# A change to a kernel

A Trainium2 kernel in Tile. Each change is traced through the code before it is run; then its result is given, and at the end why.

## The inputs

From the reference program:

~~~python
D_MODEL = 1024
BATCH = 1
SEQ = 256
DEPTH = 1
HEAD_DIM = 64
A_HEADS = 6
IDX_HEADS = 8
IDX_DIM = 64
A_TOPK_MAX = 256
A_Q_BLOCK = 128
B_SLOTS = 4
B_PATTERNS = ((128, 1), (512, 4), (2048, 16))
B_GROUPS = 3
B_PAD = 2048
B_Q_BLOCK = 64
C_HEADS = 6
C_BLOCK = 256
C_TOPK = 3
C_Q_CHUNK = 32
N_BUCKETS = 32
MAX_DISTANCE = 2048
N_BIAS_HEADS = A_HEADS + B_GROUPS * B_SLOTS + C_HEADS
D_FF = 4 * D_MODEL
PLE_DIM = 256
N_BRANCH = 3
ALPHA = (2 * DEPTH) ** 0.25
BETA = (8 * DEPTH) ** -0.25
LN_EPS = 1e-5
NEG = -1e30
IN_WIDTHS = (
    A_HEADS * HEAD_DIM, HEAD_DIM, HEAD_DIM,
    IDX_HEADS * IDX_DIM, IDX_DIM, IDX_HEADS,
    B_GROUPS * B_SLOTS * HEAD_DIM, B_SLOTS * HEAD_DIM, B_SLOTS * HEAD_DIM,
    C_HEADS * HEAD_DIM, C_HEADS * HEAD_DIM, C_HEADS * HEAD_DIM,
)
D_IN = sum(IN_WIDTHS)
SPLIT_POINTS = tuple(int(c) for c in np.cumsum(IN_WIDTHS)[:-1])
kernel_name = "hybrid_dsa_dilated_moba_deepnorm"
_drawn_inputs = setup_inputs
def setup_inputs(seed: int = 0) -> dict:
    key = jax.random.key(seed)
    ks = jax.random.split(key, 20)
    def nrm(k, shape, fan_in, gain=1.0):
        return jax.random.normal(k, shape, jnp.float32) * (gain * fan_in ** -0.5)
    def small(k, shape, s=0.02):
        return jax.random.normal(k, shape, jnp.float32) * s
    a_w = A_HEADS * HEAD_DIM
    b_w = B_SLOTS * HEAD_DIM
    c_w = C_HEADS * HEAD_DIM
    return {
        "x": jax.random.normal(ks[0], (BATCH, SEQ, D_MODEL), jnp.float32),
        "p": jax.random.normal(ks[1], (DEPTH, BATCH, SEQ, PLE_DIM), jnp.float32),
        "w_in": nrm(ks[2], (DEPTH, D_MODEL, D_IN), D_MODEL),
        "w_gate": nrm(ks[3], (DEPTH, D_MODEL, N_BRANCH * D_MODEL), D_MODEL),
        "w_br_a": nrm(ks[4], (DEPTH, a_w, D_MODEL), a_w, BETA),
        "w_br_b": nrm(ks[5], (DEPTH, b_w, D_MODEL), b_w, BETA),
        "w_br_c": nrm(ks[6], (DEPTH, c_w, D_MODEL), c_w, BETA),
        "w_out": nrm(ks[7], (DEPTH, D_MODEL, D_MODEL), D_MODEL, BETA),
        "ln1_g": 1.0 + small(ks[8], (DEPTH, D_MODEL)),
        "ln1_b": small(ks[9], (DEPTH, D_MODEL)),
        "w_up": nrm(ks[10], (DEPTH, D_MODEL, D_FF), D_MODEL, BETA),
        "w_down": nrm(ks[11], (DEPTH, D_FF, D_MODEL), D_FF, BETA),
        "w_ple_gate": nrm(ks[12], (DEPTH, D_MODEL, D_MODEL), D_MODEL),
        "w_ple": nrm(ks[13], (DEPTH, PLE_DIM, D_MODEL), PLE_DIM, BETA),
        "ln2_g": 1.0 + small(ks[14], (DEPTH, D_MODEL)),
        "ln2_b": small(ks[15], (DEPTH, D_MODEL)),
        "rel_bias": small(ks[16], (N_BUCKETS, N_BIAS_HEADS), 0.1),
    }
def setup_inputs(seed=0):
    import zlib
    import numpy as np
    out = dict(_drawn_inputs(seed))
    spreads = {}
    factors = {'ln1_g': 23.368,
     'ln1_b': 22.182,
     'ln2_g': 23.767,
     'ln2_b': 23.732,
     'rel_bias': 8.0,
     'p': 3.133,
     'w_ple_gate': 4.668,
     'w_ple': 3.118}
    for name, (base, spread) in spreads.items():
        noise = np.random.default_rng([zlib.crc32(name.encode()), seed]).standard_normal(out[name].shape)
        drawn = base * np.exp(spread * noise) if base else spread * noise
        out[name] = __import__('jax').numpy.asarray(drawn.astype(out[name].dtype))
    for name, factor in factors.items():
        out[name] = (out[name] * factor).astype(out[name].dtype)
    return out
~~~

## The kernel

This version passes the check below.

~~~python
import math
from contextlib import ExitStack
import numpy as np
import concourse.bass as bass
import concourse.tile as tile
from concourse import mybir
from concourse._compat import with_exitstack
F32 = mybir.dt.float32
F32R = mybir.dt.float32r
ALU = mybir.AluOpType
AF = mybir.ActivationFunctionType
AX = mybir.AxisListType
PSUM = bass.MemoryType.PSUM
DRAM = bass.MemoryType.DRAM
D = 1024
S = 256
KT = D // 128
DH = 64
N_BUCKETS = 32
MAX_DISTANCE = 2048
N_BIAS = 24
TOPK = 64
ALPHA = 2.0 ** 0.25
EPS = 1e-5
NEG = -1e30
GONE = -3e38
N_U = 384
AQ, AK, AV, IQ, IK, IW, BQ, BK, BV, CQ, CK, CV = (
    0, 384, 448, 512, 1024, 1088, 1096, 1864, 2120, 2376, 2760, 3144)
AHEAD = 4
FIRST = 4
DV = 640
EARLY = 6
TASKS = ("4 va 5 g 6 7 g 8 g g 9 g 10 11 g 12 g g vb g 13 14 g g 15 16 g g 17 18 g g "
         "19 g c 20 g c g c 21 g c g c g c g g g c c a a a a o o o o").split()
class Apart:
    def __init__(self, t, at):
        self.t, self.at = t, at
    def __getitem__(self, key):
        o = self.at[key[1].start // 128]
        return self.t[:, o:o + 128]
    def runs(self, a, b):
        i, end = a // 128, b // 128
        while i < end:
            j = i + 1
            while j < end and self.at[j] - self.at[j - 1] == self.at[i + 1] - self.at[i]:
                j += 1
            yield 128 * i, 128 * j
            i = j
    def view(self, a, b):
        i, n = a // 128, (b - a) // 128
        step = self.at[i + 1] - self.at[i] if n > 1 else 128
        t = self.t[:, self.at[i]:self.at[i] + n * step]
        return t.rearrange("p (k c) -> p k c", c=step)[:, :, 0:128]
def blocks(t, a, b):
    return (t.view(a, b) if isinstance(t, Apart) else
            t[:, a:b].rearrange("p (k c) -> p k c", c=128))
class Weights:
    def __init__(self, tc, raw, part):
        self.tc, self.nc = tc, tc.nc
        self.raw, self.part = raw, part
        self.units, self.done, self.parts, self.after = [], 0, {}, ()
        self.subs, self.copies, self.loads = [], [], []
    def add(self, src, n, hi=None, lo=None, stage=None, by="v", urgent=0, at=(0, 0)):
        i = len(self.units)
        self.units.append((src, n, hi, lo, stage, by, urgent, at))
        return i
    def _split(self, u):
        nc = self.nc
        src, n, hi, lo, r, by, _, at = self.units[u]
        if callable(src):
            r = src()
        elif r is None:
            r = self.raw.tile([128, 1024], F32, name="raw", tag="raw")[:, :n]
        if not callable(src):
            self.loads.append(nc.sync.dma_start(r, src).ins)
        if hi is None:
            hi = self.part.tile([128, 1088], F32R, name="whi", tag="whi")
            lo = self.part.tile([128, 1216], F32R, name="wlo", tag="wlo")
            hi, lo = (t[:, o:o + n] if isinstance(o, int) else Apart(t, o)
                      for t, o in zip((hi, lo), at))
        for a, b in hi.runs(0, n) if isinstance(hi, Apart) else ():
            i = nc.scalar.copy(blocks(hi, a, b), blocks(r, a, b))
        if not isinstance(hi, Apart):
            i = nc.scalar.copy(hi, r)
        self.copies.append(i.ins)
        if by == "d":
            nc.scalar.mul(lo, r, -1.0)
            self.subs.append(nc.gpsimd.dma_start(lo, r, accum_op=ALU.add).ins)
            self.parts[u] = (hi, lo)
            return
        c = n if by == "v" else by * n // 1024
        for e, c0, c1 in ((nc.vector, 0, c), (nc.gpsimd, c, n)):
            if not isinstance(lo, Apart):
                if c0 < c1:
                    x = slice(c0, c1)
                    i = e.tensor_tensor(lo[:, x], r[:, x], hi[:, x].bitcast(F32),
                                        op=ALU.subtract)
                continue
            for x in lo.runs(c0, c1):
                i = e.tensor_tensor(blocks(lo, *x), blocks(r, *x), blocks(hi, *x).bitcast(F32),
                                    op=ALU.subtract)
        self.subs.append(i.ins)
        self.parts[u] = (hi, lo)
    def get(self, i, ahead=AHEAD):
        while self.done <= min(i + ahead, len(self.units) - 1):
            with ExitStack() as held:
                held.enter_context(self.tc.high_priority(offset=self.units[self.done][6]))
                ins = self.after
                if self.units[self.done][2] is not None:
                    ins = (*ins, self.copies[-1], self.subs[-1])
                for x in ins:
                    held.enter_context(self.tc.issue_after(x))
                self._split(self.done)
            self.done += 1
        return self.parts.pop(i)
@with_exitstack
def hybrid_layer(ctx: ExitStack, tc: tile.TileContext, x0, xn, pT, wqk, wva, wvb, wg, wbc, wba,
                 wout, wup, wdn, wpg, wple, lnrow, rel, gone, out):
    nc = tc.nc
    pe, act, dve, pool = nc.tensor, nc.scalar, nc.vector, nc.gpsimd
    keep = ctx.enter_context(tc.tile_pool(name="keep", bufs=1))
    raw = ctx.enter_context(tc.tile_pool(name="raw", bufs=5))
    part = ctx.enter_context(tc.tile_pool(name="part", bufs=5))
    queries = ctx.enter_context(ExitStack())
    qpool = queries.enter_context(tc.tile_pool(name="q", bufs=8))
    dram = ctx.enter_context(tc.tile_pool(name="dr", bufs=1, space=DRAM))
    mm = ctx.enter_context(tc.tile_pool(name="mm", bufs=3, space=PSUM))
    banks = ctx.enter_context(tc.tile_pool(name="banks", bufs=1, space=PSUM))
    W = Weights(tc, raw, part)
    def turns(ids):
        while True:
            for i in ids:
                yield banks.tile([128, 512], F32, name=f"b{i}", tag=f"b{i}")
    ps_s, ps_t, ps_v, ps_a = turns((0, 1, 2)), turns((3,)), turns((4,)), turns((0, 1, 3, 2, 4))
    ident = keep.tile([128, 128], F32, name="ident")
    pool.memset(ident, 0.0)
    eye = pool.affine_select(ident, ident, pattern=[[-1, 128]], compare_op=ALU.not_equal, fill=1.0,
                             base=0, channel_multiplier=1)
    half = keep.tile([128, 1], F32, name="half")
    warm = keep.tile([128, 1], F32, name="warm")
    ph = keep.tile([128, 2, S], F32R, name="ph")
    pl = keep.tile([128, 2, S], F32R, name="pl")
    pool.memset(half, -0.5)
    with tc.high_priority(offset=1000):
        act.activation(warm, half, AF.Exp)
    t = banks.tile([128, 512], F32, name="b4", tag="b4")
    for _ in range(13):
        pe.transpose(t[:, 0:128], ident, ident)
    pin = tc.keep_in_program_order
    def prod(ps, a, b, first, last, hold=False, more=False, low=2):
        terms = [(0, 0), (0, 1)]
        terms.insert(low, (1, 0))
        for n, (x, y) in enumerate(terms):
            i = pe.matmul(ps, lhsT=a[x], rhs=b[y], start=first and n == 0, stop=last and n == 2,
                          skip_group_check=more)
            if hold and n == 0:
                pin(i)
        return i
    def wide(t, cs):
        h, o = cs.start // 512 * 512, cs.start % 512 // 2
        t = t[:, h:h + 512].rearrange("p (a c) -> p c a", a=2)
        return t[:, o:o + (cs.stop - cs.start) // 2]
    def pairs(ps):
        return ps.rearrange("p (c a) -> p c a", a=2)
    def inturn(t):
        return t.rearrange("p (a c) -> p c a", a=2)
    def order(ps):
        return ps.rearrange("p (c a) -> p a c", a=2)
    def halves(t):
        return t.rearrange("p (a c) -> p a c", a=2)
    def gemm(ps, units, xs, k=0, ahead=AHEAD):
        for u in units:
            hi, lo = W.get(u, ahead)
            for o in range(0, hi.shape[1], 128):
                prod(pairs(ps), (hi[:, o:o + 128], lo[:, o:o + 128]), xs[k], k == 0, k == len(xs) - 1,
                     low=TURN["g"][k])
                k += 1
    mid = ctx.enter_context(ExitStack())
    pm = mid.enter_context(tc.tile_pool(name="pm", bufs=1))
    one = ctx.enter_context(ExitStack())
    right = lambda n, b: one.enter_context(tc.tile_pool(name=n, bufs=b, side="right"))
    p1, k1, kp = (right(n, b) for n, b in (("p1", 1), ("k1", 2), ("kp", 3)))
    xh = p1.tile([128, KT, S], F32R, name="xh")
    xl = p1.tile([128, KT, S], F32R, name="xl")
    xs = [(inturn(xh[:, k]), inturn(xl[:, k])) for k in range(KT)]
    n_u = [0]
    G = pm.tile([128, 24, S], F32, name="G")
    early = G.rearrange("p i s -> p (i s)").rearrange("p (u c) -> p u c", c=1024)
    def add(*a, at=(0, 0), by=DV):
        i = n_u[0]
        n_u[0] += 1
        stage = early[:, i - 5] if 5 <= i < 5 + EARLY else None
        return W.add(*a, by=by if i < 58 or by == "d" else "v", at=at, stage=stage)
    LOW = {"g": (8, 168, 328, 488, 648, 776, 904, 1032), "c": (40, 200, 360, 520, 648),
           "a": (40, 200, 360, 520, 680, 840)}
    TURN = {"g": (0, 2, 1, 2, 2, 0, 1, 2), "c": (2, 0, 2, 1, 2), "a": (2, 1, 2, 2, 2, 0)}
    u_q = [[] for _ in range(FIRST)]
    u_g, u_bc, u_ba, u_out = [], [], [], []
    for t in TASKS:
        if t == "va":
            u_va = [add(wva[i], 656) for i in range(4)]
        elif t == "vb":
            u_vb = [add(wvb[i], 768, at=(56, 56)) for i in range(4)]
        elif t in "gcao":
            u, w, n = {"g": (u_g, wg, 1024), "c": (u_bc, wbc, 640), "a": (u_ba, wba, 768),
                       "o": (u_out, wout, 1024)}[t]
            u.append([add(w[len(u)], n, at=(40, LOW[t]) if t in LOW else (0, 0),
                          by=615 if t == "c" else DV)])
        else:
            u_q.append([add(wqk[int(t) - FIRST], 1024, at=(40, LOW["g"]))])
    def toeplitz(h0, step):
        t = tp.tile([128, 3, 256], F32, name="T", tag="T")
        for i in range(3):
            nc.sync.dma_start(t[:, i], bass.AP(
                tensor=tabd.tensor, offset=tabd.offset + (h0 + i * step) * N_U + 1,
                ap=[[1, 128], [1, 256]]))
        return t
    def natural(t, i, a, b):
        return t[:, i, 256 - b:256 - a][:, ::-1]
    pts = [p1.tile([128, 3, 2, 128], F32R, name=f"pt{i}") for i in range(2)]
    idx = p1.tile([128, 384], F32, name="idx")
    am = p1.tile([128, 384], F32, name="am")
    V = p1.tile([128, 2, 11, 128], F32R, name="V")
    iw = p1.tile([128, 2, 8], F32, name="iw")
    relt = pm.tile([128, 56], F32, name="gap")[0:N_BIAS, 0:N_BUCKETS]
    tab = am[0:N_BIAS]
    with tc.issue_after(eye.ins):
        pool.dma_start(relt, rel)
    far = idx[0:N_BIAS, 128:384]
    b = _buckets()
    ends = np.nonzero(np.diff(b, append=-1))[0] + 1
    with tc.issue_after(pool.tensor_copy(far[:, 0:16], relt[:, 0:16]).ins):
        pool.dma_start(tab, gone)
    for k, (n0, n1) in enumerate(zip(ends[15:-1], ends[16:])):
        pool.tensor_copy(far[:, n0:n1], relt[:, 16 + k:17 + k].to_broadcast([N_BIAS, n1 - n0]))
    pool.tensor_tensor(tab[:, 128:384], tab[:, 128:384], far, op=ALU.subtract)
    tabd = dram.tile([N_BIAS, N_U], F32, name="tabd")
    pool.dma_start(tabd, tab)
    pool.memset(idx, 0.0)
    pool.affine_select(idx[:, 0:128], idx[:, 0:128], pattern=[[-1, 128]], compare_op=ALU.is_ge,
                       fill=NEG, base=0, channel_multiplier=1)
    pool.affine_select(idx[:, 128:384], idx[:, 128:384], pattern=[[-1, 256]],
                       compare_op=ALU.is_ge, fill=NEG, base=128, channel_multiplier=1)
    QC = (slice(0, 128), slice(128, 384))
    def mmbank(shape):
        t = mm.tile([128, 512], F32, name="mm", tag="mm")
        return t[:, 0:256] if shape == 256 else t
    last = [None, None]
    banks_first = [False]
    def freed(*ins):
        if banks_first[0]:
            W.after = tuple(i.ins for i in ins)
        return ins[0].ins
    def q_pair(ps, scale=-0.125):
        q = qpool.tile([128, 2, S], F32R, name="q", tag="q")
        hi, lo, ps = halves(q[:, 0]), halves(q[:, 1]), order(ps)
        i = (act.mul(hi, ps, scale),
             dve.scalar_tensor_tensor(lo, ps, scale, hi.bitcast(F32), op0=ALU.mult,
                                      op1=ALU.subtract))
        freed(*i)
        last[:] = (x.ins for x in i)
        return q
    def k_pair(a, b=None):
        k = (kp if b is None else k1).tile([128, 2, S], F32R, name="k", tag="k")
        for d, ps in ((slice(0, 128), a),) if b is None else ((slice(0, 64), a),
                                                             (slice(64, 128), b)):
            hi, lo, ps = halves(k[d, 0]), halves(k[d, 1]), order(ps)
            freed(act.copy(hi, ps), dve.tensor_tensor(lo, ps, hi.bitcast(F32), op=ALU.subtract))
        return k
    n_g, n_c = [0], [0]
    def fill(what):
        for w in what:
            if w == "g":
                ps = mmbank(256)
                gemm(ps, u_g[n_g[0]], xs)
                freed(act.activation(halves(G[:, n_g[0]]), order(ps), AF.Tanh, scale=0.5))
                n_g[0] += 1
                continue
            f = n_c[0]
            n_c[0] += 1
            hi, lo = W.get(u_bc[f][0])
            ps = mmbank(512).rearrange("p (i s) -> p i s", i=2)
            for i, (k0, k1) in enumerate(((3, 5), (5, 8))):
                for k in range(k0, k1):
                    c = slice((k - 3) * 128, (k - 2) * 128)
                    prod(pairs(ps[:, i]), (hi[:, c], lo[:, c]),
                         (inturn(op[:, k, 0]), inturn(op[:, k, 1])), k == k0,
                         k == k1 - 1, low=TURN["c"][k - 3])
            g = G[:, 3 * f + 1:3 * f + 3]
            g, ps = ([halves(g[:, i]) for i in range(2)], [order(ps[:, i]) for i in range(2)])
            for i, o in ((1, ps[1]), (0, g[0])):
                dve.scalar_tensor_tensor(o, g[i], 1.0, ps[i], op0=ALU.add, op1=ALU.mult)
            freed(dve.tensor_tensor(g[0], g[0], ps[1], op=ALU.add))
    def feat(f, ahead=AHEAD):
        ps = mmbank(256)
        gemm(ps, u_q[f], xs, ahead=ahead)
        if f > 8:
            next(side, None)
        return ps
    def logits(k, *qs, hs=(1, 0)):
        ss = [next(ps_s if n < 3 else ps_t)[:, 0:384] for n in range(2 * len(qs))]
        with tc.high_priority(offset=500):
            for n, q in enumerate(qs):
                for b in ((0, 1), (1, 0))[n]:
                    c = slice(b * 128, (b + 1) * 128)
                    for i, (x, y) in enumerate(((1, 0), (0, 0), (0, 1))):
                        for h in hs:
                            d = slice(64 * h, 64 * h + 64)
                            m = pe.matmul(ss[2 * n + h][:, QC[b]], lhsT=q[d, x, c],
                                          rhs=k[d, y, 0:128 * (b + 1)], start=i == 0, stop=i == 2)
                            if b or n or i or h != hs[0]:
                                tc.keep_in_program_order(m)
        return ss
    op = pm.tile([128, 8, 2, S], F32R, name="op")
    def values(units, n, h0, heads, withiw):
        pss = [mmbank(512) for _ in range(2)]
        done = []
        for i in range(4):
            hi, lo = W.get(units[i], AHEAD - (i == 3))
            for j in range(2):
                k = 2 * i + j
                c = slice(j * n, (j + 1) * n)
                for b in range(2):
                    t = slice(b * 128, (b + 1) * 128)
                    done.append(prod(pairs(pss[b][:, :n]), (xh[:, k, t], xl[:, k, t]),
                                     (inturn(hi[:, c]), inturn(lo[:, c])),
                                     k == 0, k == KT - 1).ins)
        v_out(pss, n, h0, heads, withiw)
        return done
    def v_out(pss, n, h0, heads, withiw):
        for b in range(2):
            src = pss[b][:, :heads * DH].rearrange("p (h d) -> p h d", d=DH)
            if withiw:
                act.copy(iw[:, b], pss[b][:, heads * DH:n])
            freed(act.copy(V[:, b, h0:h0 + heads, 0:DH], src),
                  dve.tensor_tensor(V[:, b, h0:h0 + heads, DH:128], src,
                                    V[:, b, h0:h0 + heads, 0:DH].bitcast(F32), op=ALU.subtract))
    n_pt = [0]
    def attend(P, vh, o, h):
        pt = pts[n_pt[0] % 2]
        n_pt[0] += 1
        t = next(ps_t)[:, 0:384]
        for i in range(3):
            pe.transpose(t[:, 128 * i:128 * i + 128], P[:, 128 * i:128 * i + 128], ident)
        x = t.rearrange("p (b c q) -> p b q c", b=3, q=2)
        hi, lo = (pt[:, :, y].rearrange("p b (q c) -> p b q c", q=2) for y in range(2))
        act.copy(hi, x)
        dve.tensor_tensor(lo, x, hi.bitcast(F32), op=ALU.subtract)
        v = next(ps_v)
        for i, (b0, b1) in enumerate(((0, 2), (2, 3))):
            pe.matmul(v[:, 256 * i:].rearrange("p (m c q) -> p m c q", c=64, q=2), lhsT=V[:, i, vh],
                      rhs=pt[:, b0:b1].rearrange("p b a (q c) -> p (b a) c q", q=2),
                      start=i == 0, stop=i == 1)
        v = v.rearrange("p (b a t) -> p b a t", b=2, a=2)
        x = wk2.tile([64, 2, 2, 128], F32, name="ov", tag="ov")
        act.copy(x, v[64:128])
        dve.tensor_tensor(x, v[0:64], x, op=ALU.add)
        dve.tensor_tensor(o[64 * h:64 * h + 64].rearrange("p (b t) -> p b t", b=2), x[:, :, 0],
                          x[:, :, 1], op=ALU.add)
    def pair_out(o, kt):
        act.copy(op[:, kt, 0], o)
        dve.tensor_tensor(op[:, kt, 1], o, op[:, kt, 0].bitcast(F32), op=ALU.subtract)
    def scale_rows(P, den):
        r = sm.tile([128, 2], F32, name="r", tag="r")
        dve.reciprocal(r, den)
        for b in range(2):
            act.mul(P[:, QC[b]], P[:, QC[b]], r[:, b:b + 1])
    def head(s, t0, t1, vh, o, h):
        e = wk.tile([128, 384], F32, name="e", tag="e")
        mx = sm.tile([128, 2], F32, name="mx", tag="mx")
        den = sm.tile([128, 2], F32, name="den", tag="den")
        for b, t in enumerate((t0, t1)):
            dve.tensor_tensor_reduce(e[:, QC[b]], s[h][:, QC[b]], t, op0=ALU.add, op1=ALU.min,
                                     scale=1.0, scalar=-GONE, accum_out=mx[:, b:b + 1])
        for b in range(2):
            act.activation(e[:, QC[b]], e[:, QC[b]], AF.Exp, bias=mx[:, b:b + 1], scale=-1.0,
                           accum_out=den[:, b:b + 1])
        scale_rows(e, den)
        attend(e, vh, o, h)
    def slots(qs, k, Ts, vh, o, adds, two):
        es = [wk2.tile([128, 3, 384], F32, name="eb", tag="eb") for _ in range(2)]
        mxs = [sm.tile([128, 2, 3], F32, name="mxb", tag="mxb") for _ in range(2)]
        for g in range(3):
            if two and g == 0:
                s = logits(k, qs[1], qs[0])
                s, ss = s[2:], s[:2]
            else:
                s = ss if two and g == 1 else logits(k, qs[g])
            for h in range(2):
                for b, t in enumerate((natural(Ts[h], g, 128, 256), natural(Ts[h], g, 0, 256))):
                    dve.tensor_tensor_reduce(es[h][:, g, QC[b]], s[h][:, QC[b]], t, op0=ALU.add,
                                             op1=ALU.min, scale=1.0, scalar=-GONE,
                                             accum_out=mxs[h][:, b, g:g + 1])
        for h in range(2):
            e = es[h]
            m = sm.tile([128, 2], F32, name="mx", tag="mx")
            den = sm.tile([128, 2], F32, name="den", tag="den")
            dve.tensor_reduce(m, mxs[h], axis=AX.X, op=ALU.min)
            for b in range(2):
                act.activation(e[:, :, QC[b]], e[:, :, QC[b]], AF.Exp, bias=m[:, b:b + 1],
                               scale=-1.0, accum_out=den[:, b:b + 1])
            adds.tensor_tensor(e[:, 0], e[:, 0], e[:, 1], op=ALU.add)
            adds.tensor_tensor(e[:, 0], e[:, 0], e[:, 2], op=ALU.add)
            scale_rows(e[:, 0], den)
            attend(e[:, 0], vh + h, o, h)
    with ExitStack() as begin:
        st = begin.enter_context(tc.tile_pool(name="st", bufs=1, side="right"))
        sh = st.tile([128, KT, FIRST * 128], F32R, name="sh")
        st.tile([128, 32], F32, name="gap")
        sl = st.tile([128, KT, FIRST * 128], F32R, name="sl")
        st.tile([128, 16], F32, name="pad")
        g0 = G.rearrange("p i s -> p (i s)").rearrange("p (k c) -> p k c", k=KT)
        cut = [((0, 384), (384, 768)) if k == 0 else ((0, 768),) for k in range(KT)]
        with tc.high_priority(offset=1000):
            for k in range(KT):
                for i, (a, b) in enumerate(cut[k]):
                    e = nc.scalar if i else nc.sync
                    e.dma_start(g0[:, k, a:b], x0[k, :, a:b])
            for k in range(KT):
                act.copy(xh[:, k], g0[:, k, 0:S])
                for a, b in cut[k]:
                    a = max(a, S)
                    act.copy(sh[:, k, a - S:b - S], g0[:, k, a:b])
                dve.tensor_tensor(xl[:, k], g0[:, k, 0:S], xh[:, k].bitcast(F32), op=ALU.subtract)
                dve.tensor_tensor(sl[:, k], g0[:, k, S:], sh[:, k].bitcast(F32), op=ALU.subtract)
        first = [next(ps_s if f < 3 else ps_t)[:, 0:S] for f in range(FIRST)]
        for k in range(KT):
            for i, (w, x) in enumerate(((sh, xh), (sh, xl), (sl, xh))):
                for f in range(FIRST):
                    pe.matmul(pairs(first[f]), lhsT=w[:, k, 128 * f:128 * f + 128],
                              rhs=inturn(x[:, k]),
                              start=k == i == 0, stop=k == KT - 1 and i == 2)
        iq = [q_pair(ps, 0.125) for ps in first]
    tp, wk, wk2, sm = (right(n, b) for n, b in (("tp", 3), ("wk", 3), ("wk2", 2), ("sm", 6)))
    ps = feat(4)
    kI, kA = k_pair(ps[0:64], ps[0:64]), k_pair(ps[64:128], ps[64:128])
    done = values(u_va, 328, 0, 5, True)
    def visit(j, s):
        r = wk2.tile([128, 768], F32, name="ri", tag="eb")
        r = r.rearrange("p (h k) -> p h k", h=2)
        for h in range(2):
            with tc.issue_after(W.copies[10]) if j == 3 else ExitStack():
                act.activation(r[:, h], s[h], AF.Relu)
            n = 2 * j + h
            dve.scalar_tensor_tensor(idx[:, QC[1]], r[:, h, QC[1]], iw[:, 1, n:n + 1],
                                     idx[:, QC[1]], op0=ALU.mult, op1=ALU.add)
            act.mul(r[:, h, QC[0]], r[:, h, QC[0]], iw[:, 0, n:n + 1])
            pool.tensor_tensor(idx[:, QC[0]], idx[:, QC[0]], r[:, h, QC[0]], op=ALU.add)
        yield
    for j in range(4):
        if j % 2:
            s = s[2:]
        else:
            with tc.issue_after(done[14]):
                s = logits(kI, iq[j], iq[j + 1], hs=((1, 0), (0, 1))[j // 2])
        rows = visit(j, s)
        if j < 3:
            for _ in rows:
                pass
    def topk():
        for r in range(TOPK // 8):
            with tc.issue_after(last[1]):
                for b in range(2):
                    m8 = sm.tile([128, 8], F32, name="m8", tag="m8")
                    dve.max(m8, idx[:, QC[b]])
                    dve.match_replace(idx[:, QC[b]], in_to_replace=m8, in_values=idx[:, QC[b]],
                                      imm_value=GONE)
            yield
        dve.tensor_scalar(am, idx, -2e38, -NEG, op0=ALU.is_gt, op1=ALU.mult)
    side = topk()
    def opair():
        return wk2.tile([128, S], F32, name="o", tag="o")
    for j in range(2):
        ps = feat(5 + 4 * j, AHEAD - 1)
        k = k_pair(ps)
        fill("g")
        if j == 0:
            for _ in rows:
                pass
        qs = []
        for g in range(3):
            qs.append(q_pair(feat(6 + 4 * j + g)))
            if g:
                fill("g")
        o = opair()
        with tc.issue_after(W.loads[13]):
            Ts = [toeplitz(6 + 2 * j + h, 4) for h in range(2)]
        slots(qs, k, Ts, 1 + 2 * j, o, (pool, dve)[j], j == 0)
        pair_out(o, 3 + j)
        banks_first[0] = True
        fill("g")
    pr = tp.tile([128, 3, 256], F32, name="T", tag="T")[:, 0:2]
    nc.sync.dma_start(pr, pT)
    act.copy(ph, pr)
    dve.tensor_tensor(pl, pr, ph.bitcast(F32), op=ALU.subtract)
    values(u_vb, 384, 5, 6, False)
    fill("g")
    for j in range(3):
        ps = feat(13 + 2 * j)
        k = k_pair(ps)
        q = q_pair(feat(14 + 2 * j))
        s = logits(k, q)
        o = opair()
        for h in range(2):
            n = 2 * j + h
            if n % 3 == 0:
                T = toeplitz(18 + n, 1)
            head(s, natural(T, n % 3, 128, 256), natural(T, n % 3, 0, 256), 5 + n, o, h)
            fill("g")
        pair_out(o, 5 + j)
    for _ in side:
        pass
    T = None
    q = q_pair(feat(19))
    for j in range(3):
        s = logits(kA, q)
        o = opair()
        for h in range(2):
            n = 2 * j + h
            if n % 3 == 0:
                T = toeplitz(n, 1)
            ta = wk.tile([128, 384], F32, name="ta", tag="ta")
            with tc.issue_after(W.subs[-3]):
                pool.tensor_tensor(ta[:, 0:128], natural(T, n % 3, 128, 256), am[:, 0:128],
                                   op=ALU.add)
                pool.tensor_tensor(ta[:, 128:384], natural(T, n % 3, 0, 256), am[:, 128:384],
                                   op=ALU.add)
            head(s, ta[:, 0:128], ta[:, 128:384], 0, o, h)
            if h and j < 2:
                q = q_pair(feat(20 + j))
            fill("gc")
        pair_out(o, j)
    fill("gggcc")
    W.after = ()
    one.close()
    p2 = ctx.enter_context(tc.tile_pool(name="p2", bufs=1, side="right", reuse_waits="tile"))
    store = p2.tile([128, 14080], F32R, name="store")
    rows1 = p2.tile([128, 2, D], F32, name="rows1")
    p2.tile([128, 256], F32, name="gap")
    X = p2.tile([128, 2, D], F32, name="X", tag="X")
    PL = p2.tile([128, 2, D], F32, name="PL", tag="PL")
    p2.tile([128, 72], F32, name="pad")
    def row_load(t, i, e=act):
        e.dma_start(t, lnrow[i:i + 2].rearrange("r d -> (r d)").partition_broadcast(128)
                    .rearrange("p (r d) -> p r d", r=2))
    with tc.issue_after(W.loads[-1]):
        row_load(rows1, 0, nc.sync)
    wo = store[:, 0:8192].rearrange("p (k a c) -> p k a c", k=4, a=2)
    u_out = [u[0] for u in u_out]
    u_out += [add(wout[4 + i], 1024, wo[:, i, 0], wo[:, i, 1]) for i in range(4)]
    u_ple = [add(wple[i], 1024) for i in range(2)]
    u_pg = [add(wpg[i], 1024) for i in range(8)]
    UP = 64, 80
    u_up = [[add(wup[i], 1024, at=UP)] for i in range(32)]
    H = (slice(0, 512), slice(512, 1024))
    class Wide:
        def __init__(self, units, stat, cut=(H, H)):
            self.units, self.stat, self.cut, self.ws = units, stat, cut, {}
            self.acc = [[next(ps_a) for _ in H] for _ in range(2)]
        def get(self, k, ahead=AHEAD):
            if k not in self.ws:
                self.ws[k] = W.get(self.units[k], ahead)
        def go(self, acc, k, b, cs, first, last, hold=False, more=False):
            hi, lo = self.ws[k]
            prod(pairs(acc), self.stat(k, b), (wide(hi, cs), wide(lo, cs)), k == first, k == last,
                 hold, more)
        def step(self, k, ahead=AHEAD, bs=(0, 1), last=None, whole=None):
            self.get(k, ahead)
            for b in bs:
                for c, cs in enumerate(H):
                    end = (whole or len(self.units)) if cs in self.cut[b] else last
                    self.go(self.acc[b][c], k, b, cs, 0, end - 1)
        def finish(self, ks, done, spare):
            for k in ks:
                self.ws[k] = W.get(self.units[k], min(AHEAD, ks[-1] - k + spare))
            for b in range(2):
                for c, cs in enumerate(self.cut[b]):
                    whole = cs in H
                    acc = self.acc[b][c] if whole else mmbank(256)
                    for k in ks:
                        self.go(acc, k, b, cs, 0 if whole else ks[0], ks[-1])
                    done(b, c, acc)
    T2 = (slice(0, 128), slice(128, 256))
    mt, made = [], []
    def merge(p):
        hi, lo = W.get(u_ba[p][0])
        ps = mmbank(512).rearrange("p (f s) -> p f s", f=2)
        for f in range(2):
            for k in range(3):
                c = slice((3 * f + k) * 128, (3 * f + k + 1) * 128)
                prod(pairs(ps[:, f]), (hi[:, c], lo[:, c]),
                     (inturn(op[:, k, 0]), inturn(op[:, k, 1])), k == 0, k == 2,
                     low=TURN["a"][3 * f + k])
        g6 = G[:, 6 * p:6 * p + 6].rearrange("p (f i) s -> p f i s", f=2)
        g = g6[:, :, 0]
        for f in range(2):
            o = halves(g[:, f])
            dve.scalar_tensor_tensor(o, o, 1.0, order(ps[:, f]), op0=ALU.add, op1=ALU.mult)
        dve.tensor_tensor(g, g, g6[:, :, 1], op=ALU.add)
        for f in range(2):
            o = 8192 + 512 * (2 * p + f)
            m = store[:, o:o + 512].rearrange("p (a s) -> p a s", a=2)
            i = (act.mul(m[:, 0], g[:, f], 0.5),
                 dve.scalar_tensor_tensor(m[:, 1], g[:, f], 0.5, m[:, 0].bitcast(F32),
                                          op0=ALU.mult, op1=ALU.subtract))
            mt.append(m)
            made.append([x.ins for x in i])
    outp = Wide(u_out, lambda k, b: (mt[k][:, 0, T2[b]], mt[k][:, 1, T2[b]]))
    for p in range(4):
        merge(p)
    for k in range(4):
        W.after = made[5] if k == 3 else made[3][1:]
        outp.step(k)
    W.after = ()
    mid.close()
    queries.close()
    p3 = ctx.enter_context(tc.tile_pool(name="p3", bufs=1, reuse_waits="tile"))
    w2 = ctx.enter_context(tc.tile_pool(name="w2", bufs=2, reuse_waits="tile"))
    s2 = ctx.enter_context(tc.tile_pool(name="s2", bufs=4, reuse_waits="tile"))
    more = p3.tile([128, 4096], F32R, name="more")
    Y = p3.tile([128, 2, D], F32, name="Y")
    x1 = p3.tile([128, 2, KT, 2, 128], F32R, name="x1", tag="x1")
    with tc.issue_after(W.loads[-1]):
        nc.sync.dma_start(X, xn)
    st = {}
    def stats(y, b, c, n):
        if c == 0:
            st[b] = s2.tile([128, 3, 6], F32, name="st", tag="st")
        pin(dve.bn_stats(st[b][:, c], y))
        if c < n - 1:
            return None
        mv = s2.tile([128, 2], F32, name="mv", tag="mv")
        rs = s2.tile([128, 1], F32, name="rs", tag="rs")
        pin(dve.bn_aggr(mv, st[b][:, 0:n]))
        pin(dve.tensor_scalar(rs, mv[:, 1:2], EPS, None, op0=ALU.add))
        pool.tensor_tensor(rs, rs, half, op=ALU.pow)
        return mv, rs
    def norm1(dst, y, mr, rows, cs):
        return dve.scalar_tensor_tensor(dst, y, mr[0][:, 0:1], rows[:, 0, cs], op0=ALU.subtract,
                                        op1=ALU.mult)
    def norm2(dst, mr, rows, cs, src=None):
        return dve.scalar_tensor_tensor(dst, dst if src is None else src, mr[1], rows[:, 1, cs], op0=ALU.mult,
                                        op1=ALU.add)
    mr, pt = {}, {}
    def n1(b, c):
        pin(norm1(Y[:, b, H[c]], Y[:, b, H[c]], mr[b], rows1, H[c]))
    def n2(b, c):
        return pin(norm2(Y[:, b, H[c]], mr[b], rows1, H[c]))
    def ln1(b, c, acc):
        y = Y[:, b, H[c]]
        pin(dve.scalar_tensor_tensor(y, X[:, b, H[c]], ALPHA, acc, op0=ALU.mult, op1=ALU.add))
        if (b, c) == (1, 0):
            n2(0, 0)
        mr[b] = stats(y, b, c, 2)
        if (b, c) == (0, 1):
            n1(0, 0)
    def turn(b, c, ps):
        pt[b, c] = ps = ps.rearrange("p (k t) -> p k t", t=128)
        for k in range(4):
            pin(pe.transpose(ps[:, k], Y[:, b, (4 * c + k) * 128:(4 * c + k + 1) * 128], ident))
        return act.copy(x1[:, b, 4 * c:4 * c + 4, 0], ps)
    def low(b, c):
        k = slice(4 * c, 4 * c + 4)
        return pin(dve.tensor_tensor(x1[:, b, k, 1], pt[b, c], x1[:, b, k, 0].bitcast(F32),
                                     op=ALU.subtract))
    outp.finish((4, 5, 6, 7), ln1, 5)
    wp = [W.get(u, 0) for u in u_ple]
    for i in range(4):
        if i == 3:
            turn(0, 0, next(ps_a))
            low(0, 0)
        b, cs = i // 2, H[i % 2]
        t = slice(b * 128, (b + 1) * 128)
        ps = mmbank(512)
        for k in range(2):
            prod(pairs(ps), (ph[:, k, t], pl[:, k, t]), (wide(wp[k][0], cs), wide(wp[k][1], cs)),
                 k == 0, k == 1, True)
        act.mul(PL[:, b, cs], ps, 0.5)
    def ple(b, c, acc):
        sg = w2.tile([128, D], F32, name="sg", tag="a8")[:, 0:512]
        act.activation(sg, acc, AF.Tanh, scale=0.5)
        p = PL[:, b, H[c]]
        dve.scalar_tensor_tensor(p, sg, 1.0, p, op0=ALU.add, op1=ALU.mult)
        dve.scalar_tensor_tensor(acc, Y[:, b, H[c]], ALPHA, p, op0=ALU.mult, op1=ALU.add)
    pg = Wide(u_pg, lambda k, b: (x1[:, b, k, 0], x1[:, b, k, 1]))
    def gate(k, b, c):
        pg.get(k, 0)
        pg.go(pg.acc[b][c], k, b, H[c], 0, 7, True)
    def split(k, *after):
        W.after = after
        pg.get(k, 0)
    n1(1, 0)
    n2(1, 0)
    n1(0, 1)
    gate(0, 0, 0)
    gate(0, 0, 1)
    gate(1, 0, 0)
    i0 = turn(1, 0, mmbank(512))
    i1 = low(1, 0)
    gate(1, 0, 1)
    split(2, i1.ins)
    def some(k, b, c, terms):
        for x, y in terms:
            pin(pe.matmul(pairs(pg.acc[b][c]), lhsT=pg.stat(k, b)[x], rhs=wide(pg.ws[k][y], H[c]),
                          start=False, stop=False))
    for c in range(2):
        some(2, 0, c, ((0, 0), (1, 0)))
    for k in range(2):
        for c in range(2):
            gate(k, 1, c)
    n2(0, 1)
    n1(1, 1)
    i1 = n2(1, 1)
    split(3, i1.ins)
    split(4, i1.ins)
    for c in range(2):
        some(2, 0, c, ((0, 1),))
    for c in range(2):
        gate(2, 1, c)
    i0 = [turn(b, 1, mmbank(512)) for b in range(2)]
    i1 = [low(b, 1) for b in range(2)]
    W.after = i0[1].ins, i1[1].ins
    pg.get(5)
    W.after = ()
    for k in range(3, 8):
        pg.step(k)
    for b in range(2):
        for c in range(2):
            ple(b, c, pg.acc[b][c])
    SEQ = ((0, 1), 2, 3, 6, (4, 5), 7, (8, 9), 10, (11, 12), 13, (14, 15), 16, (17, 18), 19,
           (20, 21), 22, 23, 24, 25)
    LATE = range(26, 32)
    PAIRS = [k for k in SEQ if isinstance(k, tuple)]
    hT, at, room = {}, 0, 0
    for k in (*SEQ, *LATE):
        i = PAIRS.index(k) if k in PAIRS else -1
        n = 512 if i < 0 else 1792
        if i in (0, 1):
            t = p2.tile([128, 2048], F32R, name=("X", "PL")[i], tag=("X", "PL")[i])[:, 0:n]
        elif i in (2, 3) or k == 2:
            t = more[:, room:room + n]
            room += n
        else:
            t = store[:, at:at + n]
            at += n
        hT[k] = t.rearrange("p (a c) -> p a c", a=2)
    assert at <= 14080 and room <= 4096
    wr, wt = {}, {}
    def load(i):
        wr[i] = r = xr[:, i % 2] if i else p3.tile([128, 2, D], F32, name="rows", tag="rows")
        k1, k2 = PAIRS[i]
        nc.sync.dma_start(r[:, 0], wdn[k1])
        for h in range(2):
            nc.sync.dma_start(r[:, 1, H[h]], wdn[k2, :, H[1 - h]])
    def form(i):
        t = p3.tile([128, 2, D], F32, name="rows", tag="rows") if i % 2 else Y
        wt[i] = t = t.rearrange("p b d -> p (b d)")
        r = wr[i].rearrange("p b d -> p (b d)")
        yield dve.tensor_tensor(t[:, 0:1024], r[:, 512:1536], r[:, 0:1024], op=ALU.subtract)
        yield dve.tensor_tensor(r[:, 512:1024], r[:, 1024:1536], t[:, 0:512], op=ALU.subtract)
        yield dve.tensor_tensor(t[:, 1024:1536], r[:, 1536:2048], r[:, 512:1024],
                                op=ALU.subtract)
    def last_part(i):
        if 0 < i < len(PAIRS) - 2:
            later.append(i + 2)
        return wt[i][:, 1024:1536]
    later = []
    u_dn, steps = {}, {}
    for k in (*SEQ, *LATE):
        if k in PAIRS:
            i = PAIRS.index(k)
            u_dn[k] = [add(f, n) for f, n in (
                (lambda i=i: wr[i][:, 1], 1024), (lambda i=i: wt[i][:, 0:1024], 1024),
                (lambda i=i: wr[i][:, 0], 1024), (lambda i=i: last_part(i), 512))]
        elif k < 30:
            u_dn[k] = [add(wdn[k], 1024, by="d" if k in (26, 27) else DV)]
    for i in range(1, len(PAIRS)):
        behind = u_dn[PAIRS[i - 1]][1:] if i > 1 else u_dn[2] + u_dn[3] + u_dn[6]
        for n, u in enumerate(behind):
            steps[u] = i, n
    going = {}
    def relu2(dst, ps):
        dve.tensor_reduce(dst, ps.rearrange("p a t b -> p b t a"), axis=AX.X, op=ALU.add)
        act.activation(dst, dst, AF.Relu)
        act.activation(dst, dst, AF.Square)
    half_of = {k: p for p in PAIRS for k in p}
    a8 = spare = None
    for f in range(32):
        if f == 16:
            with tc.issue_after(W.loads[-1]):
                load(0)
            with tc.issue_after(W.subs[-1]):
                for _ in form(0):
                    pass
        ps = mmbank(512).rearrange("p (a t b) -> p a t b", a=2, b=2)
        hi, lo = W.get(u_up[f][0])
        cs = [slice(k * 128, (k + 1) * 128) for k in range(KT)]
        for k, c in enumerate(cs):
            pe.matmul(ps, lhsT=hi[:, c], rhs=x1[:, :, k].rearrange("p b a t -> p a t b"),
                      start=k == 0, stop=False)
        for k, c in enumerate(cs):
            pe.matmul(ps[:, 0], lhsT=lo[:, c], rhs=x1[:, :, k, 0].rearrange("p b t -> p t b"),
                      start=False, stop=k == KT - 1)
        if f not in half_of:
            spare = f % 2 == 0
            q = (p3.tile([128, 2, 128], F32, name="q1", tag="q1") if spare else
                 w2.tile([128, 8, 128], F32, name="a8", tag="a8")[:, 0:2])
            relu2(q, ps)
            q = q.rearrange("p b t -> p (b t)")
            act.copy(hT[f][:, 0], q)
            dve.tensor_tensor(hT[f][:, 1], q, hT[f][:, 0].bitcast(F32), op=ALU.subtract)
            continue
        j = half_of[f].index(f)
        if j == 0:
            a8 = w2.tile([128, 8, 128], F32, name="a8", tag="a8")
        relu2(a8[:, 2 * j:2 * j + 2], ps)
        if j == 0:
            continue
        a21, a11, a22, a12, *sums = (a8[:, j] for j in range(8))
        pool.tensor_tensor(sums[0], a21, a22, op=ALU.add)
        pool.tensor_tensor(sums[1], sums[0], a11, op=ALU.subtract)
        pool.tensor_tensor(sums[2], a11, a21, op=ALU.subtract)
        pool.tensor_tensor(sums[3], a12, sums[1], op=ALU.subtract)
        h = hT[half_of[f]]
        q = a8[:, 1:8].rearrange("p j t -> p (j t)")
        act.copy(h[:, 0], q)
        dve.tensor_tensor(h[:, 1], q, h[:, 0].bitcast(F32), op=ALU.subtract)
    xr = p3.tile([128, 2, 2, D], F32, name="xr", tag="x1")
    for i in (1, 2):
        load(i)
    P = {2: pg.acc[1][0], 3: pg.acc[1][1], 4: pg.acc[0][0], 8: pg.acc[0][1], 7: next(ps_a)}
    P.update((i, mmbank(512)) for i in (5, 1, 6))
    fresh = {1, 5, 6, 7}
    def onto(i, a, b, end=False):
        prod(pairs(P[i]), a, b, i in fresh, end, more=True)
        fresh.discard(i)
    def weights(u):
        n = W.done
        w = W.get(u, min(AHEAD, u_dn[25][0] - u))
        while later:
            load(later.pop(0))
        for n in range(n, W.done):
            if n in steps:
                with tc.issue_after(W.subs[n]):
                    next(going.setdefault(steps[n][0], form(steps[n][0])))
        return w
    def plain(k, w, ids, end=False):
        for i in ids:
            b, c = {2: (1, 0), 3: (1, 1), 4: (0, 0), 8: (0, 1)}[i]
            t, cs = slice(128 * b, 128 * b + 128), H[c]
            onto(i, (hT[k][:, 0, t], hT[k][:, 1, t]), (wide(w[0], cs), wide(w[1], cs)), end)
    TERMS = ((2, 2, 1), (3, 6, 0)), ((7, 5, 1), (5, 3, 0)), ((1, 0, 0), (6, 4, 1)), ((4, 1, 0),)
    for k in SEQ[:-2]:
        if k not in PAIRS:
            plain(k, weights(u_dn[k][0]), (4, 8, 3, 2) if k == 23 else (3, 2, 4, 8), k == 23)
            continue
        for u, terms in zip(u_dn[k], TERMS):
            hi, lo = weights(u)
            for i, a, c in terms:
                a = slice(128 * a, 128 * a + 128)
                onto(i, (hT[k][:, 0, a], hT[k][:, 1, a]), (wide(hi, H[c]), wide(lo, H[c])),
                     k == PAIRS[-1] and i in (1, 5, 6, 7))
    def plus(o, a, b):
        return dve.tensor_tensor(o, a, b, op=ALU.add).ins
    rows2 = p3.tile([128, 2, D], F32, name="rows", tag="rows")
    row_load(rows2, 2)
    p1, p5, v2, v3 = (Y[:, i // 2, H[i % 2]] for i in range(4))
    v = w2.tile([128, D], F32, name="a8", tag="a8")
    v4, v35 = (v[:, h] for h in H)
    act.copy(p1, P[1])
    act.copy(p5, P[5])
    plus(v2, P[6], p1)
    plus(v3, P[7], v2)
    summed = plus(P[4], P[4], v3)
    plus(v35, v3, p5)
    plus(P[8], P[8], v35)
    plus(v4, v2, p5)
    w24 = [W.get(u_dn[k][0], 25 - k) for k in (24, 25)]
    for k, w in zip((24, 25), w24):
        plain(k, w, (3, 2), k == 25)
    plus(P[2], P[2], p1)
    CUT = H, (H[0], slice(512, 768), slice(768, 1024))
    ends = [mmbank(256) for _ in CUT[1][1:]]
    for i, acc in enumerate(ends):
        c = slice(256 * i, 256 * i + 256)
        plus(acc, P[3][:, c], v4[:, c])
    for i in (4, 8):
        for k, w in zip((24, 25), w24):
            plain(k, w, (i,))
    def ln2(b, c, acc):
        cs = CUT[b][c]
        mr = stats(acc, b, c, len(CUT[b]))
        if c < len(CUT[b]) - 1:
            return
        rows = out[b * 128:(b + 1) * 128]
        parts = list(zip(CUT[b], accs[b]))
        for h, p in parts[1:2] + parts[0:1] + parts[2:]:
            norm1(p, p, mr, rows2, h)
        if b:
            h, p = parts.pop(1)
            act.mul(X[:, 1, h], p, mr[1])
            pool.tensor_tensor(X[:, 1, h], X[:, 1, h], rows2[:, 1, h], op=ALU.add)
            nc.scalar.dma_start(rows[:, h], X[:, 1, h])
        for h, p in parts:
            norm2(X[:, b, h], mr, rows2, h, p)
            nc.sync.dma_start(rows[:, h], X[:, b, h])
    xw = p3.tile([128, 2, 2, D], F32R, name="xw", tag="x1")
    for i in range(2):
        u_dn[30 + i] = [add(wdn[30 + i], 1024, xw[:, i, 0], xw[:, i, 1])]
    X = p2.tile([128, 2, D], F32, name="X", tag="X")
    W.after = summed,
    ws = {k: W.get(u_dn[k][0], min(AHEAD, 31 - k)) for k in LATE}
    accs = (P[4], P[8]), (P[2], *ends)
    for b in range(2):
        t = slice(128 * b, 128 * b + 128)
        for c, cs in enumerate(CUT[b]):
            for k in LATE:
                hi, lo = ws[k]
                prod(pairs(accs[b][c]), (hT[k][:, 0, t], hT[k][:, 1, t]), (wide(hi, cs), wide(lo, cs)),
                     False, k == 31, more=True)
            ln2(b, c, accs[b][c])
def _buckets():
    n = np.arange(S)
    nf = np.maximum(n, 1).astype(np.float32)
    half = N_BUCKETS // 2
    large = half + (np.log(nf / np.float32(half)) / np.float32(math.log(MAX_DISTANCE / half))
                    * np.float32(N_BUCKETS - half)).astype(np.int32)
    return np.where(n < half, n, np.minimum(large, N_BUCKETS - 1))
def _gone():
    t = np.zeros((N_BIAS, N_U), np.float32)
    d = np.arange(N_U) - 128
    t[:, d < 0] = -NEG
    for g, (win, dil) in enumerate(((128, 1), (512, 4), (2048, 16))):
        t[6 + 4 * g:10 + 4 * g, (d < 0) | (d > win) | (d % dil != 0)] = -NEG
    return t
def _cols(w, cols):
    w = w[:, cols]
    n = w.shape[1] // 128
    kt = w.shape[0] // 128
    return w.reshape(kt, 128, n, 128).transpose(2, 1, 0, 3).reshape(n, 128, kt * 128)
def _layout(x, p, w_in, w_gate, w_br_a, w_br_b, w_br_c, w_out, ln1_g, ln1_b, w_up, w_down,
            w_ple_gate, w_ple, ln2_g, ln2_b, rel_bias):
    x = x[0]
    w_in = w_in[0]
    ar = lambda o, n: np.arange(o, o + n)
    pair = lambda base, j: ar(base + 128 * j, 128)
    iq = np.concatenate([pair(IQ, j) for j in range(4)])
    feats = []
    feats.append(np.concatenate([ar(IK, 64), ar(AK, 64)]))
    for j in range(2):
        feats.append(pair(BK, j))
        feats += [ar(BQ + g * 256 + j * 128, 128) for g in range(3)]
    for j in range(3):
        feats += [pair(CK, j), pair(CQ, j)]
    feats += [pair(AQ, j) for j in range(3)]
    va = np.concatenate([ar(AV, 64), ar(BV, 256), ar(IW, 8)])
    vb = ar(CV, 384)
    def turns(w, n=512):
        m = len(w)
        return w.reshape(m, -1, n // 2, 2).transpose(0, 1, 3, 2).reshape(m, -1)
    def moving(w, j):
        n = w.shape[1]
        w = turns(w, n)
        kt = w.shape[0] // 128
        return w.reshape(kt // j, j, 128, n).transpose(0, 2, 1, 3).reshape(kt // j, 128, j * n)
    gate = np.concatenate([ar(b * D + f * 128, 128) for f in range(8) for b in range(3)])
    br = np.concatenate([w_br_a[0], w_br_b[0], w_br_c[0]], axis=0)
    br = _cols(br, np.arange(D))
    arrays = {
        "x0": np.concatenate([x.T.reshape(KT, 128, S), w_in[:, iq].reshape(KT, 128, 512)], axis=2),
        "xn": x.reshape(2, 128, D).transpose(1, 0, 2),
        "pT": p[0, 0].T.reshape(2, 128, S).transpose(1, 0, 2),
        "wqk": _cols(w_in, np.concatenate(feats)),
        "wva": moving(w_in[:, va], 2),
        "wvb": moving(w_in[:, vb], 2),
        "wg": _cols(w_gate[0], gate),
        "wbc": br[:, :, 384:],
        "wba": br[:, :, :384].reshape(4, 2, 128, 384).transpose(0, 2, 1, 3).reshape(4, 128, 768),
        "wout": turns(w_out[0]).reshape(8, 128, D),
        "wup": _cols(w_up[0], np.arange(4 * D)),
        "wdn": turns(w_down[0]).reshape(32, 128, D),
        "wpg": turns(w_ple_gate[0]).reshape(8, 128, D),
        "wple": turns(w_ple[0]).reshape(2, 128, D),
        "lnrow": np.stack([ln1_g[0], ln1_b[0], ln2_g[0], ln2_b[0]]),
        "rel": rel_bias.T,
        "gone": _gone(),
    }
    return {n: np.ascontiguousarray(a) for n, a in arrays.items()}
def kernel(**inputs):
    import concourse.bacc as bacc
    from concourse.bass_utils import run_bass_kernel_spmd
    laid = _layout(**{n: np.asarray(a) for n, a in inputs.items()})
    nc = bacc.Bacc("TRN2", target_bir_lowering=False, num_devices=1)
    arrays, args = {}, []
    for n, a in laid.items():
        arrays[f"in_{n}_dram"] = a
        args.append(nc.dram_tensor(f"in_{n}_dram", a.shape, F32, kind="ExternalInput").ap())
    args.append(nc.dram_tensor("out_0_dram", (S, D), F32, kind="ExternalOutput").ap())
    with tile.TileContext(nc, schedule_with_timeline_sim=True) as tc:
        hybrid_layer(tc, *args)
    r = run_bass_kernel_spmd(nc, [arrays], core_ids=[0])
    return np.asarray(r.results[0]["out_0_dram"]).reshape(1, S, D)
~~~

## The check

Each version is built for the chip and then run in the instruction-level simulator with its race detector on. The run must end, and the outputs must be finite and agree with the reference within bounds. A version can fail by a data race, a semaphore race, a deadlock, NaN or inf, wrong values, a read of memory that it has not written, or a refusal by the build. The simulator fills memory that was never written with NaN and refuses most reads of bytes that still belong to an earlier tile. Tile gives a tile its slot at its first write; tiles of one tag take their slots in the order in which the code first writes them, while other ready work may be reordered; a deadlock over slots is found when the kernel is built.

## Change 1, to the kernel above

~~~diff
--- before.py
+++ after.py
@@ -536,7 +536,7 @@
     one.close()
     p2 = ctx.enter_context(tc.tile_pool(name="p2", bufs=1, side="right", reuse_waits="tile"))
     store = p2.tile([128, 14080], F32R, name="store")
-    rows1 = p2.tile([128, 2, D], F32, name="rows1")
+    rows1 = p2.tile([128, 2, D], F32, name="rows1", tag="rows1")
     p2.tile([128, 256], F32, name="gap")
     X = p2.tile([128, 2, D], F32, name="X", tag="X")
     PL = p2.tile([128, 2, D], F32, name="PL", tag="PL")
@@ -728,8 +728,8 @@
     for b in range(2):
         for c in range(2):
             ple(b, c, pg.acc[b][c])
-    SEQ = ((0, 1), 2, 3, 6, (4, 5), 7, (8, 9), 10, (11, 12), 13, (14, 15), 16, (17, 18), 19,
-           (20, 21), 22, 23, 24, 25)
+    SEQ = ((0, 1), 2, (3, 4), 5, (6, 7), 8, (9, 10), 11, (12, 13), 14, (15, 16), 17, (18, 19), 20,
+           (21, 22), 23, 24, 25)
     LATE = range(26, 32)
     PAIRS = [k for k in SEQ if isinstance(k, tuple)]
     hT, at, room = {}, 0, 0
@@ -738,6 +738,8 @@
         n = 512 if i < 0 else 1792
         if i in (0, 1):
             t = p2.tile([128, 2048], F32R, name=("X", "PL")[i], tag=("X", "PL")[i])[:, 0:n]
+        elif i == 4:
+            t = p2.tile([128, 2048], F32R, name="rows1", tag="rows1")[:, 0:n]
         elif i in (2, 3) or k == 2:
             t = more[:, room:room + n]
             room += n
@@ -770,13 +772,13 @@
     for k in (*SEQ, *LATE):
         if k in PAIRS:
             i = PAIRS.index(k)
-            u_dn[k] = [add(f, n) for f, n in (
-                (lambda i=i: wr[i][:, 1], 1024), (lambda i=i: wt[i][:, 0:1024], 1024),
-                (lambda i=i: wr[i][:, 0], 1024), (lambda i=i: last_part(i), 512))]
+            u_dn[k] = [add(f, n, by=by) for f, n, by in (
+                (lambda i=i: wr[i][:, 1], 1024, "d" if i else DV), (lambda i=i: wt[i][:, 0:1024], 1024, DV),
+                (lambda i=i: wr[i][:, 0], 1024, DV), (lambda i=i: last_part(i), 512, DV))]
         elif k < 30:
-            u_dn[k] = [add(wdn[k], 1024, by="d" if k in (26, 27) else DV)]
+            u_dn[k] = [add(wdn[k], 1024)]
     for i in range(1, len(PAIRS)):
-        behind = u_dn[PAIRS[i - 1]][1:] if i > 1 else u_dn[2] + u_dn[3] + u_dn[6]
+        behind = u_dn[PAIRS[i - 1]][1:] if i > 1 else u_dn[PAIRS[0]][2:] + u_dn[2]
         for n, u in enumerate(behind):
             steps[u] = i, n
     going = {}
~~~

### Trace

1. The diff in order.
 - `rows1` gets the explicit tag "rows1" in p2 (bufs=1, 8192 bytes per partition).
 - `SEQ` goes from seven pairs to eight: (0,1),(3,4),(6,7),(9,10),(12,13),(15,16),(18,19),(21,22). The singles are 2,5,8,11,14,17,20,23,24,25.
 - Pair index 4, (12,13), takes a new tile of tag "rows1" for `hT`.
 - Each pair with i ≥ 1 has its first unit, `wr[i][:, 1]`, split by "d"; units 26 and 27 go back to `DV`.
 - `behind` for i = 1 becomes `u_dn[PAIRS[0]][2:] + u_dn[2]` instead of `u_dn[2] + u_dn[3] + u_dn[6]`. This alters the keys of `steps`, hence when `form(1)` is advanced.

2. Space for `hT`. In `store`: pair indices 5, 6, 7 take 3 × 1792 = 5376. Singles 5,8,11,14,17,20,23,24,25 plus 26–31 are 15 × 512 = 7680. The sum is 13056 ≤ 14080. In `more`: 512 for k = 2 plus 2 × 1792 is 4096 ≤ 4096. Both assertions hold.

3. Does the reuse of "rows1" hit a live buffer? The new tile is 2048 × 4 = 8192 bytes, the same size. Its first write is `act.copy(h[:, 0], q)` at f = 13. The last reads of `rows1` are the norm1/norm2 calls, ending at `i1 = n2(1, 1)`, which come earlier in the code. The slot passes only after every accessor of the old tile, and none of those depends on f = 13. Closed.

4. Does the loop over f still meet both halves of a pair together? `half_of` holds consecutive numbers, so `a8` is allocated at j = 0 and finished at the next f. At f = 16 `load(0)` and `form(0)` now run between the two halves of (15,16). They touch tag "rows" and `Y`, not `a8`. Closed.

5. Is the "d" route legal for a callable source? `r = src()` gives `wr[i][:, 1]`, an SBUF slice. `nc.scalar.mul(lo, r, -1.0)` writes `lo` rounded, and then the GpSimd queue accumulates `r`. The Trainium skill says per-element accumulate during a DMA is SWDGE only, and `nc.gpsimd.dma_start` is that queue. The mul and the DMA both touch `lo`, so Tile orders them. The later overwrite of `wr[i]` by `form(i)` or `load(i+2)` is ordered behind the read of `r`. `subs` still gets one entry per unit. Closed.

6. Who advances `form(1)`, and when? The keys are now: `steps[(0,1)[2]] = (1,0)`, `steps[(0,1)[3]] = (1,1)`, `steps[u_dn[2]] = (1,2)`. The only consumer is in `weights`:
 `n = W.done` … `w = W.get(u, min(AHEAD, u_dn[25][0] - u))` … `for n in range(n, W.done): if n in steps: … next(going.setdefault(steps[n][0], form(steps[n][0])))`.
 So a key fires only if its unit is split inside a `weights` call. Three `next` calls are needed for the three subtractions of `form`.

7. Where are the units of (0,1) split? Let U be the number of `u_up[31][0]`. The units are added in the order up, then SEQ, before the f loop: (0,1)[0..3] are U+1..U+4, unit 2 is U+5, (3,4)[0..3] are U+6..U+9. The f loop calls `W.get(u_up[f][0])` with the default `ahead=AHEAD` = 4, and `get` runs while `self.done <= min(i + ahead, …)`.
 - f = 0: units up to `u_up[4]`, no down unit.
 - f = 28: i = U−3, splits through U+1, which is (0,1)[0].
 - f = 29: through U+2; f = 30: through U+3.
 - f = 31: through U+4, which is (0,1)[3]. `W.done` is then U+5.
 This agrees with `load(0)` and `form(0)` standing at f == 16, ahead of those splits.

8. The first trips of `weights`.
 - `weights(U+1)`: n = U+5; get splits U+5; done = U+6. Key U+5 is present: one `next` on `form(1)`. It makes the "rows" tile `t` and writes `t[:, 0:1024]`, stopping at the first yield.
 - `weights(U+2)`: splits U+6, (3,4)[0], reading `wr[1][:, 1]`. No key.
 - `weights(U+3)`: splits U+7, (3,4)[1], reading `wt[1][:, 0:1024]`, which is written. Key U+7 is in `u_dn[PAIRS[1]][1:]`, so it advances `form(2)`, not `form(1)`.
 - `weights(U+4)`: splits U+8, (3,4)[2], reading `wr[1][:, 0]`. Its columns 512:1024 should have been rewritten by the second subtraction and were not. Key U+8 advances `form(2)`.
 - `weights(U+5)`: splits U+9, (3,4)[3], through `last_part(1)`, which returns `wt[1][:, 1024:1536]`.

9. Can anything else write `wt[1][:, 1024:1536]`? The only writer is the third statement of `form(1)`: `yield dve.tensor_tensor(t[:, 1024:1536], r[:, 1536:2048], …)`. Keys U+3 and U+4 lie below `n` in the first `weights` call, and `n` never goes back. No code drains `going`; only the `form(0)` call at f == 16 is iterated fully. So those 512 columns have no writer under this tile. The slot of tag "rows" (bufs=1) held `wr[0]` before, so its bytes belong to that earlier tile. `nc.scalar.copy(hi, r)` in `_split` reads them first.

10. Is the same true of later pairs? For i = 2..7 `behind` is `u_dn[PAIRS[i - 1]][1:]`, three units at U+7 and above, all split inside `weights`. Each such form gets three calls. With eight pairs the last, `form(7)`, is odd and takes a "rows" tile before `rows2`; its readers are traced before `row_load(rows2, 2)`, so that order closes.

11. Weighing. The stale half of `wr[1][:, 0]` would give wrong values, but the run reaches the unwritten columns of `wt[1]` one unit later, and that read is refused by the simulator before any output is compared. It depends on unit counts fixed at trace time, so it occurs on every schedule. The spaces, the "rows1" reuse and the "d" route hold. The forecast is a read of memory that its tile never wrote and that still holds the data of `wr[0]`.

Verdict before the run: it reads memory that it has not written, or goes out of bounds (chance of passing: 4 in 100).

### Result

The version read memory that it had not written, or went out of bounds.

~~~text
RuntimeError: Attempt to read data for sbuf tensor rows_4463 (id: 553) accessed memory that's potentially conflicting with
  - rows_3978 (line 753, id: 491)
~~~

## Trying a fix

Step 9 found this fault: `rows_4463` is likely `wt[1]`, and `rows_3978`, made at line 753, the earlier `wr[0]` whose bytes its unwritten columns still hold. `form(1)` needs all three subtractions traced before the splits that step 8 numbers U+7, U+8 and U+9.

~~~diff
--- before.py
+++ after.py
@@ -778,7 +778,6 @@
         elif k < 30:
             u_dn[k] = [add(wdn[k], 1024)]
-    for i in range(1, len(PAIRS)):
-        behind = u_dn[PAIRS[i - 1]][1:] if i > 1 else u_dn[PAIRS[0]][2:] + u_dn[2]
-        for n, u in enumerate(behind):
+    for i in range(2, len(PAIRS)):
+        for n, u in enumerate(u_dn[PAIRS[i - 1]][1:]):
             steps[u] = i, n
     going = {}
@@ -832,4 +831,7 @@
     for i in (1, 2):
         load(i)
+    with tc.issue_after(W.subs[-1]):
+        for _ in form(1):
+            pass
     P = {2: pg.acc[1][0], 3: pg.acc[1][1], 4: pg.acc[0][0], 8: pg.acc[0][1], 7: next(ps_a)}
     P.update((i, mmbank(512)) for i in (5, 1, 6))
~~~

All of `form(1)` is now traced after `load(1)` and before any unit of (3, 4) is split. The readers of `wr[0]` were traced by f = 31, so its slot can pass without waiting on later code. Pairs 2 to 7 keep three keys each, and no space total changes. The remaining risk is a fault hidden so far in the seven "d" splits or the "rows1" reuse, both of which look ordered. Chance of passing: 87 in 100.

The patched version passed the check.

The pass bears out the missing steps of `form(1)` and shows no second fault in the simulator; the patched version was not run on a chip. It cures the fault. "all three subtractions traced before the splits" asks too much: U+7 needs the first, U+8 the second, U+9 the third. Pair 1 gives up its interleaving with the splits; any place after `load(1)` and before U+7's split would serve.

## Why change 1 failed

The rule that decides is the checker's: most reads of bytes that still belong to an earlier tile are refused, that of `nc.scalar.copy(hi, r)` here among them. That the write is missing follows from the code, since a key in `steps` counts only for a unit split during a `weights` call. Before the change the keys of pair 1 were the units 2, 3 and 6, all split inside `weights`. A chip would be harmed: the code leaves `wr[0]` leftovers in a weight operand (not run).

The trace in hindsight. The forecast before the change was right, and for the right cause; steps 7 to 9 decided it. Step 5 errs in one clause, though its conclusion stands: `form(i)` does not later overwrite what the "d" unit reads. It writes only columns 512:1024 of `wr[i]`, while the unit reads `wr[i][:, 1]`; only `load(i+2)` overwrites those columns. Recounted: `store` 5376 + 7680 = 13056, `more` 512 + 3584 = 4096, U+5 for unit 2, U+6 to U+9 for (3,4). The second fault of step 8, `wr[1][:, 0]` used before its columns 512:1024 are rewritten, has the same cause. The patched version lacks it, because the second subtraction is traced before U+8 is split. Its pass also shows no objection in the simulator to the "rows1" reuse or the "d" route.

To carry over. When a generator's steps are keyed to work units, count which units the prefetch has already split before the only loop that advances the generator starts; a key below that point never fires, and each such key leaves the generator one step short of its end.
